# A change to a kernel

A Trainium2 kernel in raw Bass. Each change is traced through the code before it is run; then its result is given, and at the end why.

## The inputs

From the reference program:

~~~python
D_MODEL = 1024
BATCH = 1
SEQ = 256
DEPTH = 2
HEAD_DIM = 64
MOBA_HEADS = D_MODEL // (2 * HEAD_DIM)
MOBA_BLOCK = 256
MOBA_TOPK = 3
NSA_HEADS = D_MODEL // (2 * HEAD_DIM)
NSA_KV_GROUPS = 2
NSA_HEADS_PER_GROUP = NSA_HEADS // NSA_KV_GROUPS
NSA_CMP_BLOCK = 32
NSA_CMP_STRIDE = 16
NSA_CMP_HIDDEN = 256
NSA_SLC_BLOCK = 64
NSA_TOPN = 16
NSA_WINDOW = 512
NSA_FORCE_SCORE = 1e6
FOX_HEADS = D_MODEL // HEAD_DIM
D_FF = 4 * D_MODEL
REL_BUCKETS = 32
REL_MAX_DISTANCE = 1024
QUERY_BLOCK = 128
SEQ_ALIGN = MOBA_BLOCK
RMS_EPS = 1e-5
NEG_INF = -1e30
MOBA_W = MOBA_HEADS * HEAD_DIM
NSA_W = NSA_HEADS * HEAD_DIM
NSA_KV_W = NSA_KV_GROUPS * HEAD_DIM
EVEN_SPLITS = (MOBA_W, MOBA_W, MOBA_W, NSA_W) + (NSA_KV_W,) * 6 + (3 * NSA_HEADS,)
EVEN_IN = sum(EVEN_SPLITS)
FOX_W = FOX_HEADS * HEAD_DIM
ODD_SPLITS = (FOX_W, FOX_W, FOX_W, FOX_HEADS)
ODD_IN = sum(ODD_SPLITS)
N_BIAS_HEADS = MOBA_HEADS + NSA_HEADS
DEPTH_2 = 1
ATTN_HEADS = 8
ATTN_QK_DIM = 32
Q_BLOCK = 128
def setup_inputs(seed=0):
    out = dict(first_inputs(seed))
    for name, value in second_inputs(seed + 1).items():
        if name != "x":
            out[name + "_2"] = value
    return out
def setup_inputs(seed=0):
    import zlib
    import numpy as np
    out = dict(_drawn_inputs(seed))
    spreads = {}
    factors = {'mix_norm': 3.726,
     'cmp_pos_k': 7.781,
     'lambda_q1_2': 8.0,
     'lambda_k1_2': 8.0,
     'lambda_q2_2': 3.782,
     'lambda_k2_2': 34.928,
     'attn_subln_g_2': 2.985,
     'conv_b_2': 3.722,
     'ffn2_post_g_2': 3.587}
    for name, (base, spread) in spreads.items():
        noise = np.random.default_rng([zlib.crc32(name.encode()), seed]).standard_normal(out[name].shape)
        drawn = base * np.exp(spread * noise) if base else spread * noise
        out[name] = __import__('jax').numpy.asarray(drawn.astype(out[name].dtype))
    for name, factor in factors.items():
        out[name] = (out[name] * factor).astype(out[name].dtype)
    return out
~~~

## The kernel

This version passes the check below. Parts that the changes do not touch are left out, as marked.

~~~python
from contextlib import ExitStack
from itertools import groupby
import numpy as np
import concourse.bass as bass
from concourse import mybir
F32 = mybir.dt.float32
F32R = mybir.dt.float32r
BF16 = mybir.dt.bfloat16
ALU = mybir.AluOpType
ACT = mybir.ActivationFunctionType
AX = mybir.AxisListType.X
NEG = -1e30
# ... lines 13 to 50 left out
    for half in range(2):
# ... lines 52 to 77 left out
    ffn("ffn1")
    cols("w_in_2", 0, tiles(2560, 12), k8, 16)
    cols("w_in_2", 0, tiles(1536, 8), k8, 16)
    quads("w_in_2", 4096, 1024)
    cols("w_in_2", 0, tiles(0, 8), k8, 16)
    half = [("w_out_2", 0, k * 128, n * 128, 128) for k in MIXK for n in range(4)]
    half += [("w_out_2", 0, k * 128, n * 128, 128) for n in range(4, 8) for k in MIXK]
    for i in range(0, len(half), 16):
        chunks.append(half[i:i + 16])
    ffn("ffn2")
    return chunks
def pack(inputs):
    out = []
    for chunk in plan():
        parts = []
        for name, layer, rows, c, w in chunk:
            a = inputs[name][layer]
            if isinstance(rows, list):
                parts.append(np.concatenate([a[r:r + n, c:c + w] for r, n in rows], axis=0))
            else:
                parts.append(a[rows:rows + 128, c:c + w])
        out.append(np.ascontiguousarray(np.concatenate(parts, axis=1)).reshape(-1))
    return np.concatenate(out)
CONST = [("ident", 128), ("ones1024", 128), ("ones512", 128), ("head64", 128), ("tri", 128),
         ("ones", 128), ("maskq", 128), ("maskk", 128), ("ndist", 384), ("valid", 2), ("onehot", 512)]
CONST_AT = {}
_at = 0
for _n, _w in CONST:
    CONST_AT[_n] = (_at, _w)
    _at += _w
NCONST = _at
def constants():
    c = np.zeros((128, NCONST), np.float32)
    def put(name, a):
        o, w = CONST_AT[name]
        c[:a.shape[0], o:o + w] = a
    i = np.arange(128)
    put("ident", np.eye(128))
    put("ones1024", np.full((128, 128), 1.0 / 1024))
    put("ones512", np.full((128, 128), 1.0 / 512))
    put("head64", np.kron(np.eye(2), np.full((64, 64), 1.0 / 64)))
    put("tri", (i[:, None] <= i[None, :]) * 1.0)
    put("ones", np.ones((128, 128)))
    put("maskq", np.where(i[None, :] > i[:, None], NEG, 0.0))
    put("maskk", np.where(i[:, None] > i[None, :], NEG, 0.0))
    d = i[:, None] - i[None, :]
# ... lines 124 to 130 stand in the diff
VECS = [("mix0", 8), ("mix1", 8), ("mlp0", 8), ("mlp1", 8), ("final", 8), ("f1pre", 8), ("f1post", 8),
        ("mixpre", 8), ("mixpost", 8), ("f2pre", 8), ("subln", 1), ("convw", 48), ("convb", 12),
        ("dskip", 8), ("ssmg", 8), ("bf", 16), ("dtb", 16), ("alog", 16), ("lam", 128), ("posk", 16), ("posv", 16),
        ("w2k", 128), ("w2v", 128), ("table", 16)]
VEC_AT = {}
_at = 0
for _n, _w in VECS:
    VEC_AT[_n] = (_at, _w)
    _at += _w
NVEC = _at
def vectors(inputs):
    def col(a):
        return np.ascontiguousarray(np.asarray(a).reshape(-1, 128).T)
    def row(a):
        return np.broadcast_to(np.asarray(a).reshape(1, -1), (128, np.asarray(a).size))
    table = np.zeros((128, 16), np.float32)
    table[:32] = inputs["rel_bias"]
    table[32] = NEG
    conv = np.concatenate([col(inputs["conv_w_2"][0][w])[:, :, None] for w in range(4)], axis=2).reshape(128, 48)
    parts = {
        "mix0": col(inputs["mix_norm"][0]), "mix1": col(inputs["mix_norm"][1]),
        "mlp0": col(inputs["mlp_norm"][0]), "mlp1": col(inputs["mlp_norm"][1]),
        "final": col(inputs["final_norm"]), "f1pre": col(inputs["ffn1_pre_g_2"]),
        "f1post": col(inputs["ffn1_post_g_2"]), "mixpre": col(inputs["mix_pre_g_2"]),
        "mixpost": col(inputs["mix_post_g_2"]), "f2pre": col(inputs["ffn2_pre_g_2"]),
        "subln": np.concatenate([inputs["attn_subln_g_2"][0]] * 2)[:, None],
        "convw": conv, "convb": col(inputs["conv_b_2"]),
        "dskip": col(np.repeat(np.asarray(inputs["d_skip_2"]).reshape(-1), 64)),
        "ssmg": col(inputs["ssm_norm_g_2"]),
        "bf": row(inputs["odd_b_forget"]), "dtb": row(inputs["dt_bias_2"]), "alog": row(inputs["a_log_2"]),
        "lam": row(np.concatenate([np.asarray(inputs[f"lambda_{n}_2"]).reshape(-1) for n in ("q1", "q2", "k1", "k2")])),
        "posk": col(inputs["cmp_pos_k"][0]), "posv": col(inputs["cmp_pos_v"][0]),
        "w2k": np.concatenate([inputs["cmp_k_w2"][0][:128], inputs["cmp_k_w2"][0][128:]], axis=1),
        "w2v": np.concatenate([inputs["cmp_v_w2"][0][:128], inputs["cmp_v_w2"][0][128:]], axis=1),
        "table": table,
    }
    return np.ascontiguousarray(np.concatenate([parts[n] for n, _ in VECS] + [row(inputs["ffn2_post_g_2"])], axis=1))
RING = (0, 1, 2, 5, 6)
MISC = 7
LAMBDA_INIT = 0.8 - 0.6
class Eng:
    def __init__(self, g, step):
        self.g, self.step, self.n, self.met = g, step, 0, {}
    def wait_ge(self, sem, value):
        if self.met.get(sem.name, 0) < value:
            self.met[sem.name] = value
            self.g.wait_ge(sem, value)
# ... lines 178 to 189 left out
        self.drain, self.kmajor, self.after, self.fixed = drain, kmajor, after, fixed
# ... lines 191 to 231 left out
def gemms():
    return [
# ... lines 234 to 237 left out
        Gemm("hs", "small", 1, 0, 0, "ev_dve"),
# ... lines 239 to 327 left out
SEMS = ("fsum dga dgp iw smv er ct0 ct1 gated iv ptd rl eps psa psb pss pr ysq ysum acc adt ah al blk blkh blkl bt0 bt1 const cq cts cum cva cvd cz d_c d_out d_scr d_v ea "
        "ev_act ev_dve rel low ex fah fal gemm gp gq gs gz h_down0 h_down1 h_eo h_oo hi lam_a lam_d lf lo mh ml mx na "
        "d_g warm warmed y0 acc0 split d_row ht_a ht_p z0 z1 s0 s1 pre fl fy fr o_v o_p fo nb_a nb_m nb_y nrm oa oh ol om pa pce pcm pcs pct pcx pg pmm pn_v psq pt ptc pv py q0 q1 q2 q3 r ra "
        "ra2 row rq ry ry2 sbq sc sd smu sp_a sp_e sp_l sp_u spl sq sqr step_act step_dve step_pool sx sy "
        "csd table tp v0 v1 w0 w1 w2 wt x0 x1 x2 x3 xh xl y1 yd yn zero zs").split()
def build(nc, wstream, cdram, vdram, xdram, scratch, out):
    chunks = plan()
    widths = [sum(p[4] for p in c) for c in chunks]
    starts = np.concatenate([[0], np.cumsum([128 * w for w in widths])]).tolist()
    ctx = ExitStack()
    with ctx:
        S = {n: ctx.enter_context(nc.semaphore("s_" + n)) for n in SEMS}
# ... lines 340 to 349 left out
        def place(name, n, dt=F32, at=None):
# ... lines 351 to 359 left out
            return nc.alloc_sbuf_tensor_at(name, [128, n], dt, offset=o)
# ... lines 361 to 383 left out
        RB = place("rb", T + 2)
        RT = place("rt", 2 * (T + 2))
        RQ = place("rq", T)
# ... lines 387 to 398 left out
        TF = [place(f"tf{i}", 512, at=f_at) for i in range(4)]
# ... lines 400 to 410 left out
        e_bt = place("e_bt", 2 * 2944, at=list(rl))
# ... lines 412 to 451 left out
        Y = nc.alloc_sbuf_tensor_at("y", [128, KT * T], F32, offset=ah_at + 1024 * (F2 + 2))
        HT = nc.alloc_sbuf_tensor_at("ht", [128, 2 * D], F32, offset=ah_at + 1024 * (F2 + 2))
# ... lines 454 to 480 left out
        def fetch_to(e, c):
            while e.fetched < min(c + 1, len(chunks)):
# ... lines 483 to 488 left out
                src = wstream[starts[i]:starts[i] + 128 * w].rearrange("(p n) -> p n", p=128)
                e.g.dma_start(RAW[i % RAWN][:, 0:w], src).then_inc(S[f"w{i % RAWN}"], 16)
# ... lines 491 to 531 left out
        def act_gemm(e, p, after=None, drain=None, ahead=2, first=None):
# ... lines 533 to 542 left out
        def dve_gemm(e, p, behind, after=None, drain=None, ahead=2, first=None, between=None, tight=0):
# ... lines 544 to 559 left out
        def pe_cols(e, p, ks, xb, ready, after=None, part=slice(None), high=None):
# ... lines 561 to 605 left out
            for (c, split), blocks in groupby(p.blocks[part], lambda block: (block[2], p.split(block[0]))):
                blocks = list(blocks)
                if high and blocks[0][0] < p.kmajor:
                    shared = [block for block in blocks if block[0] < p.kmajor]
                    for _, same in groupby(shared, lambda block: block[1]):
                        by_half(list(same))
# ... lines 612 to 640 left out
        def pe_quad(e, p, ready, after=None):
# ... lines 642 to 765 left out
        def dve_to(p, dst, n, by=None):
            def drain(e, u):
# ... lines 768 to 773 left out
                src, r = two(PS[p.bank[u]][:, :]), rbx(2, RQ if by else RB)
                if p.split(tiles[0]):
                    tf = TF[u % 2]
                    e.link(e.g.tensor_tensor(two(tf[:, :]), src, r, ALU.mult))
                    e.settle()
                    e.g.tensor_tensor(dst[:, s], tf[:, 0:T], tf[:, T:2 * T], ALU.add).then_inc(S["ev_dve"], 1)
                else:
                    e.g.tensor_tensor(two(dst[:, s]), src, r, ALU.mult).then_inc(S["ev_dve"], 1)
# ... lines 782 to 795 left out
        def act_quad(p, dst, n, split):
            def drain(e, u):
# ... lines 798 to 801 left out
                if half == 0:
                    e.wait_ge(S["split"], split + tb + 1)
                    src, to = o[:, 16:264], dst[tb][:, 0:248]
                else:
                    src, to = o[:, 0:264], dst[tb][:, 248:512]
                e.g.activation(to, src, ACT.Copy, scale=rt(tb)).then_inc(S["ev_act"], 1)
# ... lines 808 to 848 left out
        def dve_max_biased(e, A, i, first, second):
            b, p = A.bank(i), PB[i % 4]
            e.wait_ge(S["sc"], A.base + i + 1)
            if i >= 4:
                e.wait_ge(S["tp"], A.pv(i - 4) + 1)
            e.g.tensor_tensor_reduce(p[:, 0:128], PS[b][:, 0:128], first, -1.0, 3e38, ALU.add, ALU.min, nm(i)[:, 0:1])
            e.g.tensor_tensor_reduce(p[:, 128:384], PS[b][:, 128:384], second, -1.0, 3e38, ALU.add, ALU.min,
                                     nm(i)[:, 1:2]).then_inc(S["mx"], 1)
# ... lines 857 to 862 left out
        def dve_max(e, A, i, last=True):
# ... lines 864 to 882 left out
        def pool_weigh(e, A, q, no, gate=None):
# ... lines 884 to 888 left out
        def act_out(e, dst, src, pv, base):
            e.wait_ge(S["pv"], pv)
            e.g.activation(AH[:, tile(dst)], src, ACT.Copy).then_inc(S["oh"], 1)
        def dve_out(e, dst, src, base):
            e.wait_ge(S["oh"], base + 1)
            e.g.tensor_tensor(AL[:, tile(dst)], src, f32(AH[:, tile(dst)]), ALU.subtract).then_inc(S["ol"], 1)
# ... lines 895 to 916 left out
                    e.wait_ge(S[f"q{k // 2}"], 16)
                    e.g.activation(WH[0][:, s], RAW[0][:, s], ACT.Copy).then_inc(S["hi"], 1)
                    e.wait_ge(S[f"x{k // 2}"], 16)
                act_split(e, 0, k)
            for i, s in enumerate(halves):
                e.wait_ge(S[f"v{i}"], 16)
                e.g.activation(WH[1][:, s], RAW[1][:, s], ACT.Copy).then_inc(S["hi"], 1)
            for s in halves:
                e.g.activation(Y[:, s], H[:, s], ACT.Square).then_inc(S["y0"], 1)
        def dve_begin(e):
            e.g.memset(identb[:, :], 0.0).then_inc(S["warm"], 1)
            e.split = 2
            for k in range(KT):
                if k % 2 == 0:
                    s = quarters[k // 2]
                    e.wait_ge(S["hi"], k // 2 + 1)
                    e.g.tensor_tensor(WL[0][:, s], RAW[0][:, s], f32(WH[0][:, s]), ALU.subtract).then_inc(S["lo"], 1)
                dve_split(e, 0, k)
            for i, s in enumerate(halves):
                e.wait_ge(S["hi"], 5 + i)
                e.g.tensor_tensor(WL[1][:, s], RAW[1][:, s], f32(WH[1][:, s]), ALU.subtract).then_inc(S["lo"], 1)
            e.wait_ge(S["y0"], 2)
            e.link(e.g.tensor_tensor(Y[:, 0:1024], Y[:, 0:1024], Y[:, 1024:2048], ALU.add))
            e.settle()
            e.link(e.g.tensor_tensor(Y[:, 0:512], Y[:, 0:512], Y[:, 512:1024], ALU.add))
            e.settle()
            e.g.tensor_tensor(ACC[:, :], Y[:, 0:256], Y[:, 256:512], ALU.add).then_inc(S["acc0"], 1)
        def pool_begin(e):
            e.g.memset(EPS[:, 0:1], 1e-5)
            e.g.memset(EPS[:, 1:2], 1e-6).then_inc(S["eps"], 1)
            e.wait_ge(S["d_v"], 16)
        def pool_constants(e):
            e.wait_ge(S["d_c"], 16)
            e.wait_ge(S["warmed"], 1)
            for dst, name in ((identb, "ident"), (maskqb, "maskq"), (maskkb, "maskk"), (ndistb, "ndist")):
                e.g.tensor_copy(dst[:, :], c_(name))
            for h in range(8):
                ins = e.g.tensor_scalar(slopeb[:, h * 128:h * 128 + 128], c_("ident"), 2.0 ** -(h + 1), 0.0, ALU.mult,
                                        ALU.add)
            e.link(ins)
            e.settle()
            for x, name in ((0, "tri"), (1, "tri"), (2, "ones")):
                ins = e.g.tensor_copy(trir[:, x * 128:x * 128 + 128], c_(name))
            ins.then_inc(S["const"], 1)
            e.wait_ge(S["d_v"], 16)
            e.g.tensor_tensor(g12[:, :], v_("final"), v_("f1pre"), ALU.mult).then_inc(S["const"], 1)
# ... lines 963 to 972 stand in the diff
            sp_gemm(e, G["km"])
            for name in ("cmpk", "cmpv", "qn", "ks", "ev0"):
                sp_gemm(e, G[name])
            sp_gemm(e, G["ev1"])
            sp_gemm(e, G["eo"])
        hrv = e_hr[:, :].rearrange("p (j g c n) -> p j g c n", j=2, g=2, c=4)
        pcv = e_pc[:, :].rearrange("p (b h n) -> p b h n", b=2, h=8)
        erv = e_r[:, :].rearrange("p (i g t) -> p i g t", i=2, g=2)
# ... lines 981 to 989 stand in the diff
                pos = v_("posk" if i == 0 else "posv")
                for g in range(2):
                    bv = blk[i][:, 0:480].rearrange("p (m n) -> p m n", m=16)[:, :, g * 15:g * 15 + 15]
                    s = 2 * i + g
                    win = e_r[:, s * T:s * T + T]
                    wap = bass.AP(win.tensor, win.offset, [list(win.ap[0]), [2, 16], [16, 15]])
                    ins = e.g.tensor_tensor(bv, wap, pos.unsqueeze(2).broadcast_to([128, 16, 15]), ALU.add)
                ins.then_inc(S["blk"], 1)
            e.g.memset(e_hr[:, :], 0.0).then_inc(S["zero"], 1)
            e.wait_ge(S["blkl"], 2)
            e.link(e.g.memset(e_pc[:, :], 0.0))
            e.settle()
            e.g.memset(pcv[:, 0, :, 7:15], NEG).then_inc(S["zero"], 1)
            for i in range(EVEN.n):
                if i == 8:
                    e.wait_ge(S["gated"], 2)
                pool_weigh(e, EVEN, i, i, even_gate(i))
            pool_norm(e, 1)
        def act_even(e):
            def behind_norm(e):
                hi_to(e, G["qm"].first + 3)
                e.wait(G["r"].out[0])
                src = two(TF[2][:, :])
                for g in range(2):
                    ps = slice(64 * g, 64 * g + 64)
                    e.g.activation(erv[0:64, :, g, :], src[ps, :, :], ACT.Copy)
                    ins = e.g.activation(erv[64:128, :, g, 0:T - 1], src[ps, :, 1:T], ACT.Copy)
                ins.then_inc(S["er"], 1)
            act_gemm(e, G["r"])
            act_finish(0, 1e-5)(e)
            act_gemm(e, G["qm"], after=behind_norm)
            for i in range(2):
                sl = slice(i * 480, i * 480 + 480)
                e.wait_ge(S["blk"], i + 1)
# ... lines 1024 to 1031 stand in the diff
                act_gemm(e, p)
                e.wait_ge(*p.end[0])
                if i:
                    e.wait(G["cmpk"].out[0])
                e.g.activation(e_hz[0:30, :], PS[p.bank[0]][0:30, 0:256], ACT.Exp, scale=-1.0).then_inc(S["cz"], 1)
            act_gemm(e, G["qn"])
            spread_bias(e, 1)
            act_gemm(e, G["ks"])
            spread_bias(e, 0)
            act_gemm(e, G["ev0"], drain=act_toks(G["ev0"], e_v, 0, 0))
            for tb in range(2):
                e.wait_ge(S["pcx"], tb + 1)
                e.g.activation(pcv[:, tb, :, 0:15], pcv[:, tb, :, 0:15], ACT.Exp).then_inc(S["pce"], 1)
            A = EVEN
            for i in range(A.n + 4):
                if i == 2:
                    hi_to(e, G["eo"].first)
                if i == 5:
                    act_exp_biased(e, A, 5)
                    act_gemm(e, G["ev1"], drain=act_toks(G["ev1"], e_v, 512, 0), ahead=1)
                    for tb in range(2):
                        gz = e_v[tb][:, 768:792]
                        e.wait_ge(*G["ev1"].out[tb])
                        e.g.activation(gz, gz, ACT.Exp, scale=-1.0).then_inc(S["gz"], 1)
                if i in (7, 11, 13, 15):
                    hi_part(e, G["eo"].first + 1, (7, 11, 13, 15).index(i))
                if i < A.n and i != 5:
                    act_exp_biased(e, A, i)
                if 0 <= i - 3 < A.n and i % 2:
                    act_turned(e, A, i - 3)
                if 0 <= i - 4 < A.n and even_last(i - 4):
                    d = even_pair(i - 4)
                    act_out(e, d, PS[even_bank(d)][:, 0:256], i - 4 + 1, d)
            act_gemm(e, G["eo"], drain=act_residual(S["h_eo"], 1))
        def even_pair(i):
            return i // 2 if i < 8 else 4 + (i - 8) // 4
        def even_last(i):
            return i % 2 == 1 if i < 8 else i % 4 == 3
        def even_bank(d):
            return d % 2
        def act_residual(ready, n):
            def drain(e, k):
                e.wait_ge(ready, k + 1)
                act_tile(e, n, k)
            return drain
        def dve_residual(p, ready, n):
            def drain(e, k):
# ... lines 1079 to 1091 left out
        def dve_even(e):
            def first_norm(e):
                dve_finish(0, 1e-5, then=scaled(0.125))(e)
                p = G["r"]
                e.wait_ge(*p.end[0])
                e.g.tensor_tensor(two(TF[2][:, :]), two(PS[p.bank[0]][:, :]), rbx(2), ALU.mult).then_inc(S["ev_dve"], 1)
                lo_to(e, G["km"].first)
            def table_row(e, c):
                lo_to(e, G["km"].first + 1)
                e.wait_ge(S["table"], 1)
                e.g.tensor_copy(TMP[1][0:16, 0:384], PS[3][0:16, 0:384]).then_inc(S["row"], 1)
            dve_gemm(e, G["r"], 0)
            dve_gemm(e, G["qm"], 1, first=first_norm, drain=dve_to(G["qm"], e_qm, 0, by=1),
                     between=table_row)
            for i in range(2):
                sl = slice(i * 480, i * 480 + 480)
                e.wait_ge(S["blkh"], i + 1)
                e.g.tensor_tensor(e_blkl[:, sl], blk[i][:, 0:480], f32(e_blkh[:, sl]), ALU.subtract).then_inc(S["blkl"], 1)
            lo_to(e, G["cmpk"].first + 1)
            dve_gemm(e, G["km"], 1, drain=dve_to(G["km"], e_km, 0), between=lambda e, c: lo_to(e, G["cmpv"].first))
            for i, name in enumerate(("cmpk", "cmpv")):
                p = G[name]
                dve_gemm(e, p, 0)
                e.wait_ge(S["cz"], i + 1)
                hz = e_hz[0:30, :]
                e.link(e.g.tensor_scalar(hz, hz, 1.0, None, ALU.add))
                e.settle()
                e.link(e.g.reciprocal(hz, hz))
                e.settle()
                e.g.tensor_tensor(e_hs[i][0:30, :], PS[p.bank[0]][0:30, 0:256], hz, ALU.mult).then_inc(S["ev_dve"], 1)
            dve_gemm(e, G["qn"], 0, drain=dve_to(G["qn"], e_qn, 0, by=1))
            p = G["hs"]
            o = PS[p.bank[0]]
            e.wait_ge(*p.end[0])
            e.g.tensor_copy(e_ht[:, :], o[:, 0:60])
            e.wait_ge(S["zero"], 1)
            for jb in range(2):
                for g in range(2):
                    srcv = o[:, 64 + jb * 30 + g * 15:64 + jb * 30 + g * 15 + 15]
                    ins = e.g.tensor_copy(hrv[:, jb, g, :, 0:15], srcv.unsqueeze(1).broadcast_to([128, 4, 15]))
            ins.then_inc(S["ev_dve"], 1)
            dve_gemm(e, G["ks"], 0, drain=dve_to(G["ks"], e_ks, 0))
            for name, dst, n in (("kc", e_kc, 15), ("vc", e_vc, 128)):
                p = G[name]
                e.wait_ge(*p.end[0])
                e.g.tensor_copy(dst[:, 0:n], PS[p.bank[0]][:, 0:n]).then_inc(S["ev_dve"], 1)
            dve_gemm(e, G["ev0"], 0)
            nmx = SMALL[:, 0:16]
            e.wait_ge(S["zero"], 2)
            e.wait_ge(S["bt1"], 128)
            for tb in range(2):
                n = 7 if tb == 0 else 15
                for g in range(2):
                    p = G[f"cs{g}"]
                    e.wait_ge(*p.end[0])
                    ov = PS[p.bank[0]][:, tb * 60:tb * 60 + 60].rearrange("p (h n) -> p h n", h=4)
                    s0 = 31 if tb else 159
                    ins = e.g.tensor_tensor(pcv[:, tb, 4 * g:4 * g + 4, 0:n], ov[:, :, 0:n],
                                            bt_points(g, s0, n), ALU.add)
                    if tb:
                        ins.then_inc(S["ev_dve"], 1)
                    else:
                        e.link(ins)
                if tb:
                    e.wait(G["cs1"].out[0])
                else:
                    e.settle()
                e.link(e.g.tensor_reduce(nmx[:, tb * 8:tb * 8 + 8], pcv[:, tb, :, 0:15], AX, ALU.max))
                e.settle()
                e.g.tensor_tensor(pcv[:, tb, :, 0:15], pcv[:, tb, :, 0:15],
                                  nmx[:, tb * 8:tb * 8 + 8].unsqueeze(2).broadcast_to([128, 8, 15]),
                                  ALU.subtract).then_inc(S["pcx"], 1)
            A = EVEN
            for i in range(A.n + 5):
                if i == 2:
                    dve_gemm(e, G["ev1"], 0, ahead=0)
                if i in (1, 2):
                    dve_even_sums(e, i - 1)
                if i in (6, 7):
                    dve_even_gates(e, i - 6)
                if i in (8, 9):
                    dve_even_weights(e, i - 8)
                if 16 <= i < 20:
                    lo_part(e, G["eo"].first + 1, i - 16)
                if i == 12:
                    e.wait_ge(S["pcm"], 1)
                    e.g.tensor_copy(e_ptc[0][:, :], PS[0][:, 0:256])
                    e.g.tensor_copy(e_ptc[1][:, :], PS[0][:, 256:512]).then_inc(S["ptc"], 1)
# ... lines 1180 to 1186 stand in the diff
                    lo_to(e, G["eo"].first)
                if 0 <= i - 1 < A.n and i != 4:
                    dve_reciprocal(e, A, i - 1)
                if 0 <= i - 3 < A.n and i % 2 == 0 and i != 4:
                    dve_turned(e, A, i - 3)
                if 0 <= i - 5 < A.n and even_last(i - 5):
                    d = even_pair(i - 5)
                    dve_out(e, d, PS[even_bank(d)][:, 0:256], d)
            dve_gemm(e, G["eo"], 1, drain=dve_residual(G["eo"], S["h_eo"], 1), between=behind_chunk(1))
        def dve_even_gates(e, tb):
            gz = e_v[tb][:, 768:792]
            e.wait_ge(S["gz"], tb + 1)
            e.link(e.g.tensor_scalar(gz, gz, 1.0, None, ALU.add))
            e.settle()
            e.g.reciprocal(gz, gz).then_inc(S["gated"], 1)
        def dve_even_sums(e, tb):
            ss = SMALL[:, 16 + tb * 8:24 + tb * 8]
            e.wait_ge(S["pce"], tb + 1)
            e.link(e.g.tensor_reduce(ss, pcv[:, tb, :, 0:15], AX, ALU.add))
            e.settle()
            e.g.reciprocal(ss, ss).then_inc(S["pcs"], 1)
        def dve_even_weights(e, tb):
            ss = SMALL[:, 16 + tb * 8:24 + tb * 8]
            e.wait_ge(S["pcs"], tb + 1)
            e.wait_ge(S["gated"], tb + 1)
            e.link(e.g.scalar_tensor_tensor(out=ss, in0=ss, scalar=c_("valid")[:, tb:tb + 1],
                                            in1=e_v[tb][:, 768:792:3], op0=ALU.mult, op1=ALU.mult))
            e.settle()
            e.g.tensor_tensor(pcv[:, tb, :, 0:15], pcv[:, tb, :, 0:15],
                              ss.unsqueeze(2).broadcast_to([128, 8, 15]), ALU.mult).then_inc(S["pct"], 1)
        def even_head(i):
            return i if i < 8 else 8 + 4 * (i % 2) + (i - 8) // 4
        def even_gate(i):
            if i < 8:
                return None
            j, g, br = (i - 8) // 4, i % 2, 1 + i // 2 % 2
            at = 768 + 3 * (4 * g + j) + br
            return lambda tb: e_v[tb][:, at:at + 1]
        def pe_even(e):
            def sums_and_table(e):
                pe_finish(0, [])(e)
                e.wait_ge(S["d_v"], 16)
                e.g.matmul(PS[3][0:16, 0:384], v_("table")[0:33, :], c_("onehot")[0:33, 0:384], start=True,
                           stop=True).then_inc(S["table"], 1)
            e.wait_ge(S["warm"], 1)
            for _ in range(64):
                ins = e.g.matmul(PS[MISC][:, 0:128], identb[:, :], identb[:, :], start=True, stop=True)
# ... lines 1234 to 1252 left out
            p = G["hs"]
# ... lines 1254 to 1259 left out
                    ins = e.g.transpose(o[:, c:c + 30], e_hs[i][0:30, jb * 128:jb * 128 + 128], c_("ident")[0:30, 0:30])
            ins.then_inc(S["gemm"], 1)
            pe_cols(e, G["ks"], range(8), XB, x_ready(0))
            p = G["kc"]
            e.wait(p.free[0])
            e.wait(G["hs"].out[0])
            for g in range(2):
                for jb in range(2):
                    ins = e.g.matmul(PS[p.bank[0]][64 * g:64 * g + 64, 0:15], v_("w2k", 64 * jb, 64),
                                     e_ht[:, jb * 30 + g * 15:jb * 30 + g * 15 + 15], start=jb == 0, stop=jb == 1)
            ins.then_inc(S["gemm"], 1)
            p = G["vc"]
            e.wait(p.free[0])
            for g in range(2):
                for jb in range(2):
                    ins = e.g.matmul(PS[p.bank[0]][:, g * 64:g * 64 + 64],
                                     e_hr[:, (jb * 2 + g) * 128:(jb * 2 + g) * 128 + 128],
                                     v_("w2v", 64 * jb, 64), start=jb == 0, stop=jb == 1)
            ins.then_inc(S["gemm"], 1)
            pe_toks(e, G["ev0"], x_ready(0), slice(0, 3))
            e.wait(G["kc"].out[0])
            for g in range(2):
                e.wait(G[f"cs{g}"].free[0])
            for x in range(4):
                pe_toks(e, G["ev0"], x_ready(0), slice(3 + x, 4 + x))
                for n in (2 * x, 2 * x + 1):
                    tb, j = n // 4, n % 4
                    for g in range(2):
                        ps_ = slice(64 * g, 64 * g + 64)
                        ins = e.g.matmul(PS[G[f"cs{g}"].bank[0]][:, n * 15:n * 15 + 15],
                                         e_qn[ps_, j * T + tb * 128:j * T + tb * 128 + 128], e_kc[ps_, 0:15],
                                         start=n == 0, stop=True, skip_group_check=True)
                        if n == 7:
                            ins.then_inc(S["csd"], 1)
            pe_toks(e, G["ev0"], x_ready(0), slice(7, 8))
            A = EVEN
            pe_even_scores(e, 0)
            for i in range(A.n + 4):
                if i in (2, 5):
                    pe_toks(e, G["ev1"], x_ready(0), slice(0, 4) if i == 2 else slice(4, 8))
                if i == 12:
                    e.wait_ge(S["ol"], 3)
                    e.wait_ge(S["pct"], 2)
                    for g in range(2):
                        for tb in range(2):
                            ins = e.g.transpose(PS[0][:, g * 256 + tb * 128:g * 256 + tb * 128 + 128],
                                                e_pc[:, tb * 256 + g * 128:tb * 256 + g * 128 + 128], c_("ident"))
# ... lines 1307 to 1318 stand in the diff
            for k in tiles:
                pe_cols(e, p, range(8), AB, o_ready(base), part=slice(2 * k, 2 * k + 2))
        def pe_even_scores(e, i):
            A = EVEN
            if i == 0:
                e.wait_ge(S["row"], 1)
                e.wait_ge(S["r"], 1)
            if i == 2:
                e.wait(G["even"].free.get(2))
            if i >= 4:
                e.wait_ge(S["mx"], i - 3 + 1)
            if i < 8:
                q, k, qt, kt = e_qm, e_km, i // 2 * T, i // 2 * T
            else:
                q, k, qt, kt = e_qn, e_ks, (i - 8) // 4 * T, i // 2 % 2 * T
            for at, n in ((0, 128), (128, 256)):
                for par in range(2):
                    p_, ps = slice(64 * par, 64 * par + 64), PS[A.bank(i + par)]
                    ins = e.g.matmul(ps[:, at:at + n], q[p_, qt + at:qt + at + 128], k[p_, kt:kt + n], start=True, stop=True)
                    if at:
                        ins.then_inc(S["sc"], 1)
        def o_ready(base):
            def ready(e, k):
                e.wait_ge(S["ol"], base + k + 1)
            return ready
        def pe_even_pv(e, q):
            d = even_pair(q)
            b = even_bank(d)
            if d < 2:
                e.wait(G["even"].free.get(b))
            else:
                e.wait_ge(S["ol"], d - 2 + 1)
            if q == 8:
                e.wait_ge(S["ptc"], 1)
            for x in range(2):
                e.wait(turned(q + x))
            o = [PS[b][64 * x:64 * x + 64, :] for x in range(2)]
            pt = [PT[(q + x) % 3] for x in range(2)]
            if q < 8:
                e.wait(G["ev0"].out[1])
                at = [64 * (q + x) for x in range(2)]
                start = stop = True
            else:
                j, br = (q - 8) // 4, 1 + q // 2 % 2
                if br == 1:
                    e.wait(G["vc"].out[0])
                    for x in range(2):
                        e.g.matmul(o[x][:, 0:256], e_vc[32 * j:32 * j + 32, 64 * x:64 * x + 64],
                                   e_ptc[x][32 * j:32 * j + 32, :], start=True, stop=False)
                at = [512 + 128 * (br - 1) + 64 * x for x in range(2)]
                start, stop = False, br == 2
            for x in range(2):
                e.g.matmul(o[x][:, 0:256], e_v[0][:, at[x]:at[x] + 64], pt[x][:, 0:256], start=start, stop=False)
            for x in range(2):
                e.g.matmul(o[x][:, 128:256], e_v[1][:, at[x]:at[x] + 64], pt[x][:, 256:384], start=False,
                           stop=stop).then_inc(S["pv"], 1)
# ... lines 1375 to 1394 left out
                    (turn if u % 2 else relu)(pair - 1)
                if u == FF - 1:
                    relu(pair)
            act_gemm(e, p, after=act_finish(n, 1e-5, toks=False), drain=drain)
            act_gemm(e, G[f"down{l}"], drain=act_residual(S[f"h_down{l}"], n + 1), first=lambda e: turn(FF // 2 - 1))
        def pool_mlp(e, l):
            for pair in range(FF // 2):
                e.wait_ge(S["rel"], a_no(l, pair))
                tf = TF[pair % 4][:, :]
                e.g.tensor_tensor(tf, tf, tf, ALU.mult).then_inc(S["sqr"], 1)
            pool_norm(e, 2 + 2 * l)
        def dve_mlp(e, l):
            p, d, n = G[f"up{l}"], G[f"down{l}"], 1 + 2 * l
            def turn(pair):
                s = slice(pair * 512, pair * 512 + 512)
                e.wait_ge(S["ah"], a_no(l, pair))
                e.g.tensor_tensor(AL[:, s], TF[pair % 4][:, :], f32(AH[:, s]), ALU.subtract).then_inc(S["al"], 1)
            def drain(e, u):
                pair = u // 2
                dve_high(e, p, u, TF[pair % 4][:, u % 2 * T:u % 2 * T + T]).then_inc(S["ev_dve"], 1)
                if u % 2 and pair >= 2:
                    turn(pair - 2)
            def rest(e):
                turn(FF // 2 - 2)
                turn(FF // 2 - 1)
            def squared(e):
                e.g.tensor_tensor(RQ[:, :], RB[:, 0:T], RB[:, 0:T], ALU.mult).then_inc(S["rq"], 1)
            def drain_down(e, k):
                tmp, h = TMP[k % 2], H[:, tile(k)]
                e.wait_ge(*d.end[k])
                e.wait_ge(S["rq"], n + 1)
                e.g.tensor_tensor(two(tmp[:, :]), two(PS[d.bank[k]][:, :]), rbx(2, RQ), ALU.mult).then_inc(S["ev_dve"], 1)
                e.wait(d.out[k])
                e.link(e.g.tensor_tensor(h, h, tmp[:, T:2 * T], ALU.add))
                e.settle()
                e.g.tensor_tensor(h, h, tmp[:, 0:T], ALU.add).then_inc(S[f"h_down{l}"], 1)
                dve_split(e, n + 1, k)
            dve_gemm(e, p, 1, after=dve_finish(n, 1e-5, toks=False, then=squared), drain=drain)
            dve_gemm(e, d, 0, drain=drain_down, first=rest)
        def pe_mlp(e, l):
            free = [(S["ex"], 24 if l == 0 else 39)]
            def ready(e, k):
                e.wait_ge(S["al"], a_no(l, k // 2))
            pe_cols(e, G[f"up{l}"], range(8), XB, x_ready(1 + 2 * l), after=pe_finish(1 + 2 * l, free, toks=False))
            pe_cols(e, G[f"down{l}"], range(FF), AB, ready)
        ODD = Attention(24, 16, (3, 4, MISC, 2), (5, 6), 24)
        def sp_odd(e):
            sp_gemm(e, G["ov0"])
            sp_gemm(e, G["oq"])
            e.wait_ge(S["bt0"], 128)
            e.wait_ge(S["bt1"], 128)
            e.wait_ge(S["cq"], 1)
            e.g.dma_start(bass.AP(scratch.tensor, 0, [[T, 16], [1, T]]), TMP[1][0:16, 0:T]).then_inc(S["d_scr"], 16)
            e.wait_ge(S["d_scr"], 32)
            for i in range(2):
                src = bass.AP(scratch.tensor, i * 8 * T, [[0, 128], [1, 8 * T]])
                e.g.dma_start(o_bt[i][:, :], src).then_inc(S[f"ct{i}"], 16)
            sp_gemm(e, G["ok"])
            sp_gemm(e, G["ov1"])
            sp_gemm(e, G["oo"])
        def softplus_dve(e, o, z, n, act_a, act_l):
            a, u, d = SMALL[:, 256:256 + n], SMALL[:, 320:320 + n], SMALL[:, 384:384 + n]
            e.link(e.g.tensor_scalar(a, z, -1.0, None, ALU.mult))
            e.settle()
            e.g.tensor_tensor(a, a, z, ALU.min).then_inc(S["sp_a"], 1)
            e.wait_ge(S["sp_e"], act_a)
            e.g.tensor_scalar(u, a, 1.0, None, ALU.add).then_inc(S["sp_u"], 1)
            e.wait_ge(S["sp_u"], act_a)
            e.link(e.g.tensor_scalar(d, u, -1.0, None, ALU.add))
            e.settle()
            e.link(e.g.tensor_tensor(a, a, d, ALU.subtract))
            e.settle()
            e.wait_ge(S["sp_l"], act_l)
            e.link(e.g.reciprocal(u, u))
            e.settle()
            e.link(e.g.tensor_tensor(a, a, u, ALU.mult))
            e.settle()
            e.link(e.g.tensor_tensor(o, o, a, ALU.add))
            e.settle()
            return e.g.scalar_tensor_tensor(out=o, in0=z, scalar=0.0, in1=o, op0=ALU.max, op1=ALU.add)
        def softplus_act(e, o, n, at):
            a, u = SMALL[:, 256:256 + n], SMALL[:, 320:320 + n]
            e.wait_ge(S["sp_a"], at)
            e.g.activation(a, a, ACT.Exp).then_inc(S["sp_e"], 1)
            e.wait_ge(S["sp_u"], at)
            e.g.activation(o, u, ACT.Ln).then_inc(S["sp_l"], 1)
        def act_odd(e):
            act_gemm(e, G["ov0"], after=act_finish(2, 1e-5), drain=act_quad(G["ov0"], o_v, 2, 0))
            softplus_act(e, o_lf[:, :], 32, 1)
            act_gemm(e, G["oq"])
            act_gemm(e, G["ok"])
            A = ODD
            for i in range(A.n + 4):
                if 7 <= i < 15 and i % 2:
                    hi_part(e, G["oo"].first + 1, (i - 7) // 2)
                if i < A.n:
                    act_exp_biased(e, A, i)
                if i == 3:
                    hi_to(e, G["oo"].first)
                if i == 5:
# ... lines 1495 to 1501 left out
        def dve_odd(e):
# ... lines 1503 to 1519 left out
            for i in range(A.n + 5):
# ... lines 1521 to 1524 left out
                if i < A.n:
                    at = i % 8 * T
                    e.wait_ge(S[f"ct{i // 8}"], 16)
                    dve_max_biased(e, A, i, o_bt[i // 8][:, at:at + 128], o_bt[i // 8][:, at:at + T])
# ... lines 1529 to 1663 left out
        def dve_ffn(e, f):
# ... lines 1665 to 1668 left out
            def drain(e, u):
                i = p.tiles[u][-1]
                j, tf = i // 2, TF[i // 2 % 4][:, :]
                if p.split(i):
                    src = tf
# ... lines 1674 to 1680 left out
                else:
                    src = PS[p.bank[u]][:, :]
                    e.wait_ge(*p.end[u])
                e.wait_ge(S["r"], n + 1)
                e.g.tensor_tensor(two(tf), two(src), rbx(2), ALU.mult).then_inc(S["ev_dve"], 1)
# ... lines 1686 to 1814 left out
        def dve_last(e, rest):
# ... lines 1816 to 1832 left out
            e.wait_ge(S["s0"], 2)
# ... lines 1834 to 1896 left out
        def dve_post(e, p, at, factor):
            a, b = RT[:, 0:T], RT[:, T + 2:2 * T + 2]
            gname = ("f1post", "mixpost")[at]
            def scale(k):
                src = PS[p.bank[p.unit(k)]][:, T * (k % 2):T * (k % 2) + T]
                if p.split(k):
                    e.wait_ge(S["fsum"], k + 1)
                    src = Y[:, tile(k)]
                e.g.scalar_tensor_tensor(out=Y[:, tile(k)], in0=src,
# ... lines 1906 to 1982 left out
        def act_mixer(e):
# ... lines 1984 to 2020 left out
            def mixed_high(e, t, src):
                if t in (1, 2, 3, 8, 9, 10, 11):
                    e.wait_ge(S["sy"], 8)
                e.g.activation(AH[:, tile(t)], src, ACT.Copy).then_inc(S["mh"], 1)
# ... lines 2025 to 2164 left out
        def dve_mixer(e):
# ... lines 2166 to 2221 left out
            def mixed_low(e, t, src):
                e.wait_ge(S["mh"], mixed_no(t))
                e.g.tensor_tensor(AL[:, tile(t)], src, f32(AH[:, tile(t)]), ALU.subtract).then_inc(S["ml"], 1)
# ... lines 2225 to 2404 left out
        def pe_sums(e, ones, src, no):
# ... lines 2406 to 2409 left out
            e.g.matmul(PS[NB][:, 0:T], c_(ones), src, start=True, stop=True).then_inc(S["nb_m"], 1)
# ... lines 2411 to 2474 left out
        def pe_mixer_pv(e, s):
# ... lines 2476 to 2481 left out
            hs = (2 * s, 2 * s + 1)
            for h in hs:
                e.wait(turned(A.pv_base + h))
            for h in hs:
                e.g.matmul(PS[OB][64 * (h % 2):64 * (h % 2) + 64, 0:256], m_v[0][:, 64 * h:64 * h + 64],
                           PT[(A.pv_base + h) % 3][:, 0:256], start=True, stop=False)
            for h in hs:
# ... lines 2489 to 2549 left out
def kernel(**inputs):
    import concourse.bacc as bacc
    from concourse.bass_utils import run_bass_kernel_spmd as run
    ins = {k: np.asarray(v) for k, v in inputs.items()}
    x = np.ascontiguousarray(ins["x"][0].T.reshape(KT, 128, T).transpose(1, 0, 2)).reshape(128, KT * T)
# ... lines 2555 to 2557 left out
    scratch = nc.dram_tensor("scratch", (16, 16 * 385), F32, kind="Internal").ap()
    out = nc.dram_tensor("out", (128, KT * T), F32, kind="ExternalOutput").ap()
    build(nc, aps["wstream"], aps["consts"], aps["vecs"], aps["xt"], scratch, out)
    r = run(nc, [arrays], core_ids=[0])
    y = np.asarray(r.results[0]["out"]).reshape(128, 2, D)
    return np.ascontiguousarray(y.transpose(1, 0, 2)).reshape(1, T, D)
~~~

## The check

Each version is built for the chip and then run in the instruction-level simulator with its race detector on. The run must end, and the outputs must be finite and agree with the reference within bounds. A version can fail by a data race, a semaphore race, a deadlock, NaN or inf, wrong values, a read of memory that it has not written, or a refusal by the build. The simulator fills memory that was never written with NaN and refuses most reads of bytes that still belong to an earlier tile. The race detector takes semaphore waits and drains, with what follows from them, as order. Queue order serves between TensorE's matmuls and transposes, except in the row-tile case below; on another engine it does not order a compute instruction's write after an earlier compute instruction's read, whatever the distance. It also counts as data races, when nothing orders them, two engines on one PSUM bank and 32-partition quadrant, reads included; two matmuls from different row tiles of one tiling mode into one bank and quadrant; and two Pool instructions in which different Q7 cores both read or both write the same 16 partitions, the cores being counted from each operand's start partition. A wait on an engine's compute instruction covers its earlier compute instructions. Most reads of SBUF or PSUM bytes last written under another tensor's name are refused, padding included.

## Change 1, to the kernel above

~~~diff
--- before.py
+++ after.py
@@ -124,7 +124,7 @@
     diag = np.where(d >= 0, -d, NEG)
     put("ndist", np.concatenate([diag, -(d + 128), diag], axis=1))
     put("valid", np.stack([(i >= 31) * 1.0, np.ones(128)], axis=1))
-    dist = 255 - np.arange(512)
+    dist = np.arange(512) - 127
     bucket = np.where(dist < 0, 32, sum((dist >= b).astype(int) for b in BOUNDS))
     put("onehot", (np.arange(33)[:, None] == bucket[None, :]) * 1.0)
     return c
@@ -963,10 +963,9 @@
         EVEN = Attention(0, 24, (3, 4, MISC, 2), (5, 6), 0)
         def spread_bias(e, half):
             e.wait_ge(S["d_scr"], 16)
-            hs = slice(bt_at(8 * half), bt_at(8 * half) + 7 * 384 + 256)
-            for a in range(8):
-                src = bass.AP(scratch.tensor, 8 * half * 384 + 128 - 16 * a, [[16 * 384, 16], [1, 7 * 384 + 256]])
-                e.g.dma_start(e_bt[16 * a:16 * a + 16, hs], src).then_inc(S[f"bt{half}"], 16)
+            n = 7 * 384 + 256
+            src = bass.AP(scratch.tensor, 8 * half * 384, [[1, 128], [1, n]])
+            e.g.dma_start(e_bt[:, bt_at(8 * half):bt_at(8 * half) + n], src).then_inc(S[f"bt{half}"], 16)
         def sp_even(e):
             sp_gemm(e, G["r"])
             sp_gemm(e, G["qm"])
@@ -981,9 +980,12 @@
         blk = [TMP[0], TF[3]]
         def bt_at(h):
             return (2944 if h < 8 else 0) + h % 8 * 384
-        def bt_points(g, s0, n):
-            a = e_bt[:, bt_at(8 + 4 * g) + s0:bt_at(8 + 4 * g) + s0 + 1]
-            return bass.AP(a.tensor, a.offset, [list(a.ap[0]), [384, 4], [16, n]])
+        def bt_keys(h, x, n):
+            a = e_bt[:, bt_at(h) + 255 - x:bt_at(h) + 256 - x]
+            return bass.AP(a.tensor, a.offset, [list(a.ap[0]), [-1, n]])
+        def bt_points(g, x, n):
+            a = e_bt[:, bt_at(8 + 4 * g) + 255 - x:bt_at(8 + 4 * g) + 256 - x]
+            return bass.AP(a.tensor, a.offset, [list(a.ap[0]), [384, 4], [-16, n]])
         def pool_even(e):
             e.wait_ge(S["er"], 1)
             for i in range(2):
@@ -1024,8 +1026,7 @@
                 e.g.activation(e_blkh[:, sl], blk[i][:, 0:480], ACT.Copy).then_inc(S["blkh"], 1)
             e.wait_ge(S["row"], 1)
             row = TMP[1][0:16, 0:384]
-            e.g.dma_start(bass.AP(scratch.tensor, 1, [[384, 16], [16 * 384 + 1, 16], [1, 384]]),
-                          bass.AP(row.tensor, row.offset, [list(row.ap[0]), [0, 16], [1, 384]])).then_inc(S["d_scr"], 16)
+            e.g.dma_start(bass.AP(scratch.tensor, 0, [[384, 16], [1, 384]]), row).then_inc(S["d_scr"], 16)
             act_gemm(e, G["km"])
             for i, name in enumerate(("cmpk", "cmpv")):
                 p = G[name]
@@ -1180,7 +1181,7 @@
                 if i < A.n:
                     h = even_head(i)
                     e.wait_ge(S[f"bt{h // 8}"], 128)
-                    dve_max_biased(e, A, i, e_bt[:, bt_at(h) + 128:bt_at(h) + 256], e_bt[:, bt_at(h):bt_at(h) + 256])
+                    dve_max_biased(e, A, i, bt_keys(h, 128, 128), bt_keys(h, 0, 256))
                 if i == 5:
                     dve_reciprocal(e, A, 3)
                     dve_turned(e, A, 1)
@@ -1307,12 +1308,12 @@
                     ins.then_inc(S["pcm"], 1)
                 if i % 2 and i + 1 < A.n:
                     pe_even_scores(e, i + 1)
-                if i % 2 and 0 <= i - 5 < A.n:
-                    pe_even_pv(e, i - 5)
                 if 0 <= i - 3 < A.n:
                     if i - 3 < 2:
                         e.wait(G["even"].free.get(A.turn_bank(i - 3)))
                     pe_turn(e, A, i - 3)
+                if i % 2 and 0 <= i - 5 < A.n:
+                    pe_even_pv(e, i - 5)
                 pe_begun(e, G["eo"], 0, {22: (0, 1), 24: (2, 3), 26: (4, 5)}.get(i, ()))
             pe_cols(e, G["eo"], range(8), AB, o_ready(0), part=slice(12, None))
         def pe_begun(e, p, base, tiles):
~~~

### Trace

1. The diff, hunk by hunk.
 - Hunk 1: the `dist` behind constant `onehot` goes from `255 - arange(512)` to `arange(512) - 127`. The shape stays 512 columns.
 - Hunk 2: `spread_bias` loses its `for a in range(8)` loop. One DMA over 128 partitions and 2944 columns writes `e_bt`, with one increment on `bt0` or `bt1`.
 - Hunk 3: `bt_keys` is added with step -1, and `bt_points` now steps -16 from `255 - x`.
 - Hunk 4: the table row goes to `scratch` once per head, 16 x 384, instead of 16 copies. It increments `d_scr` by 16.
 - Hunk 5: `dve_max_biased` takes its two bias operands from `bt_keys`.
 - Hunk 6: in `pe_even`, `pe_even_pv(e, i - 5)` moves below `pe_turn(e, A, i - 3)`.

2. Does the new table row give right distances? The matmul into `PS[3][0:16, 0:384]` reads `onehot` columns 0 to 383, so row h at index m holds the bias for distance m - 127, from -127 to 256. The write places head h at scratch 384h. The load for partition p, column 384(h%8)+c reads scratch at 384h + p + c, and the distance is p + c - 127. In `bt_keys(h, 128, 128)`, c = 127 - j, so the distance is p - j: j=0 gives p, j=127 gives p - 127. That is query block 0 against key block 0. In `bt_keys(h, 0, 256)`, c = 255 - j gives p + 128 - j, the second query block against all keys. Both are right.

3. Does `bt_points` still agree with its caller? The call passes `s0 = 31 if tb else 159`. For tb=0, c = 96 - 16n, so the distance is p - 31 - 16n; the last n=6 gives column 0. For tb=1, c = 224 - 16n, so the distance is p + 97 - 16n, which is (128 + p) - 31 - 16n; n=14 gives column 0. These are a compressed key's last token at 31 + 16n. The lowest column reached is 0 and nothing leaves the head's stretch.

4. Bounds and written bytes of `scratch` and `e_bt`. The row DMA writes elements 0 to 6143. The half=1 load starts at 3072 and ends at 3072 + 127 + 2943 = 6142. The half=0 load ends at 3070. Every element read was written, and `e.wait_ge(S["d_scr"], 16)` stands before each load, with the full 16 meaning the data has landed, as the Trainium skill's DMA page states. The destinations are columns 0 to 2943 for half 1 and 2944 to 5887 for half 0, inside 2 x 2944. Overlapping source rows are allowed, since a DMA source may repeat. All 128 partitions lie in dim 0 of the destination.

5. Are the operands legal for VectorE? `first` and `second` are SBUF fp32 patterns with a negative element step along the partition and dim 0 unchanged. The other input is PSUM, so only one tensor comes from PSUM. The shapes 128 and 256 match `p[:, 0:128]` and `p[:, 128:384]`. Nothing here is refused on the printed lines.

6. What now counts up `bt0` and `bt1`? Earlier, eight DMAs each did `.then_inc(S[f"bt{half}"], 16)`, and 8 x 16 = 128. Now the statement stands outside any loop, once per call. `act_even` calls `spread_bias(e, 1)` after `act_gemm(e, G["qn"])` and `spread_bias(e, 0)` after `act_gemm(e, G["ks"])`, one call each. So `bt1` ends at 16 and `bt0` at 16.
 The waits to compare are:
 - in `dve_even`, before the `cs` scores: `e.wait_ge(S["bt1"], 128)`;
 - in the attention loop, an unchanged context line of the diff: `e.wait_ge(S[f"bt{h // 8}"], 128)`;
 - in `sp_odd`: `e.wait_ge(S["bt0"], 128)` and `e.wait_ge(S["bt1"], 128)`.
 None of them was lowered to 16. Could `Eng.wait_ge` skip the wait? It emits whenever `met` is below the value, and 0 < 128, so the wait is emitted. Could one DMA add more than 16? Its argument is 16, spread over the engines that take part; the sum is 16.

7. Following it in the machine. DVE passes `G["ev0"]` and `e.wait_ge(S["zero"], 2)`, then stops at `bt1 >= 128` with the value at 16. It never issues the `tensor_tensor` into `pcv`, so `pcx` stays 0. ACT, after `ev0`, stops at `e.wait_ge(S["pcx"], tb + 1)` for tb=0. PE issues the first scores and stops later, at the latest where `pe_even_scores` at i >= 4 needs `mx`, which only the blocked DVE gives. SP cannot help, because `sp_odd` only waits on these semaphores. No printed line raises `bt1` again, and the left-out lines before the first wait show no sign of doing so; the printed builder of these increments is `spread_bias` alone.

8. Does the changed order on PE matter? For i=5, turn 2 now precedes pv(0), which waits `turned(0)` and `turned(1)`. At i=13 turn 10 precedes pv(8), which needs turns 8 and 9. At i=27 no turn takes part in the range question, since i - 3 = 24 is out, and pv(22) runs alone. Turn i-3 goes to the bank of turn i-5, whose copy out precedes it on any schedule that reaches turn i-3. The PT ring has three slots: copying turn i-3 out needs pv(i-6), issued with the pair at the previous odd i. No cycle appears in printed lines; the body of `pe_turn` is left out. The stall of step 7 comes before this loop gets far.

9. Could a race be met before the stall? The row DMA reads `TMP[1]` after `row >= 1`, and the loads wait on `d_scr`. `e_bt` is written in the same extent as before, at the same place in the ACT stream, only in one piece. The consumers of `e_bt` are all behind the wait that never passes. Nothing new is unordered among the instructions that do run.

10. Weighing. The layout rewrite is arithmetically consistent, but the increments fell from 128 to 16 while four waits kept 128. That stall is certain on every schedule and is met first in `dve_even` at `e.wait_ge(S["bt1"], 128)`. The forecast is a deadlock, with DVE waiting for ever and ACT, PE and the rest behind it.

Verdict before the run: it deadlocks (chance of passing: 3 in 100).

### Result

The version deadlocked.

~~~text
DeadlockException: Deadlock detected!
simulate(): machine quiescent with 64 timeline(s) still parked — deadlock:
  core 0 I-1414: parked on SemWait { wait: SyncWait { sync_type: semaphore, id: 198, ant_name: Some("s_pcx"), wait_mode: sem_ge_imm, wait_value: Some(1), wait_reg: None }, receive_overhead_ns: 8 }
  core 0 I-207: parked on SemWait { wait: SyncWait { sync_type: semaphore, id: 156, ant_name: Some("s_hi"), wait_mode: sem_ge_imm, wait_value: Some(21), wait_reg: None }, receive_overhead_ns: 0 }
  core 0 I-3453: parked on SemWait { wait: SyncWait { sync_type: semaphore, id: 127, ant_name: Some("s_bt1"), wait_mode: sem_ge_imm, wait_value: Some(128), wait_reg: None }, receive_overhead_ns: 11 }
[cut]
~~~

## Trying a fix

Steps 6 and 7 found it. I-3453 is parked on `s_bt1` at 128, which ends at 16; I-1414 on `s_pcx` at 1 is ACT behind it. The list is cut. All four printed waits need 16, since the single-DMA `spread_bias` is the change's aim.

~~~diff
--- before.py
+++ after.py
@@ -1140,5 +1140,5 @@
             nmx = SMALL[:, 0:16]
             e.wait_ge(S["zero"], 2)
-            e.wait_ge(S["bt1"], 128)
+            e.wait_ge(S["bt1"], 16)
             for tb in range(2):
                 n = 7 if tb == 0 else 15
@@ -1181,5 +1181,5 @@
                 if i < A.n:
                     h = even_head(i)
-                    e.wait_ge(S[f"bt{h // 8}"], 128)
+                    e.wait_ge(S[f"bt{h // 8}"], 16)
                     dve_max_biased(e, A, i, bt_keys(h, 128, 128), bt_keys(h, 0, 256))
                 if i == 5:
@@ -1443,6 +1443,6 @@
             sp_gemm(e, G["ov0"])
             sp_gemm(e, G["oq"])
-            e.wait_ge(S["bt0"], 128)
-            e.wait_ge(S["bt1"], 128)
+            e.wait_ge(S["bt0"], 16)
+            e.wait_ge(S["bt1"], 16)
             e.wait_ge(S["cq"], 1)
             e.g.dma_start(bass.AP(scratch.tensor, 0, [[T, 16], [1, T]]), TMP[1][0:16, 0:T]).then_inc(S["d_scr"], 16)
~~~

Each semaphore receives one full increment of 16, so 16 means that the whole bias half has landed, before DVE reads `e_bt` and before SP overwrites `scratch`. The stall hid everything later: the operands with steps -1 and -16, and the new order of `pe_turn` and `pe_even_pv`. Distances and ring order agree on the printed lines; the left-out `pe_turn` or another wait on 128 remains the risk. A pass is likely. Chance of passing: 86 in 100.

The patched version passed the check.

The pass confirms that 16 suffices at the printed waits and that the stall hid no second fault that this check finds; the patched version was not run on a chip. No run tested the three hunks apart; that each of the four waits had to fall follows from the count, since the printed increments bring `bt0` and `bt1` to 16 and no further. The patch cures the fault: each wait still covers the whole of its load. It gives up no part of the change, and the printed lines show no other place to mend.

## Why change 1 failed

The rule comes from the code: a wait for at least a count is never met by increments that sum to less. Before the change, the eight DMAs of the `for a in range(8)` loop supplied the whole count for each half, so the same waits were both reachable and complete. A chip would be harmed too, since the semaphore would stay short of the count there and the execute would time out (not run).

The trace in hindsight. The forecast was right. Steps 6 and 7 decided it: the count of step 6 holds, and the messages bear out step 7 for DVE and ACT. Where PE stopped is not in the printed part of the list.

Step 7 rested on left-out lines for other increments of `bt1`; the failing run settles that none brings it to 128. Step 8 left `pe_turn` unread, and step 5 said "on the printed lines". The patched version keeps the moved `pe_even_pv`, the negative steps and the new row layout, and its pass settles those doubts as far as the check goes.

To carry over. When a change alters how many instructions increment a semaphore, or by how much, as when several DMAs are merged into one, recount the total per semaphore and compare it with every wait on that name, including waits in later phases such as `sp_odd`.
